# A change to a kernel

A Trainium2 kernel in Tile for eight cores. Each change is traced through the code before it is run; then its result is given, and at the end why.

## The inputs

From the reference program:

~~~python
D_MODEL = 1024
BATCH = 1
SEQ = 512
DEPTH = 2
HEAD_DIM = 64
ROPE_THETA = 10000.0
GRID_W = 64
EPS = 1e-6
NEG_INF = -1e30
A_HEADS = 8
A_KV_HEADS = 2
A_BLOCK = 128
LRU_WIDTH = 512
LRU_BLOCKS = 8
LRU_BLOCK_W = LRU_WIDTH // LRU_BLOCKS
LRU_C = 8.0
CONV_W = 4
CONV_LEFT = 2
C_HEADS = 8
C_KV_HEADS = 2
C_HALF_WINDOW = 128
C_BLOCK = 128
D_PATTERNS = ((128, 1), (512, 4), (2048, 16))
D_GROUPS = 3
D_HEADS = 4
D_BLOCK = 64
N_BRANCH = 4
MLP_HIDDEN = 4 * D_MODEL
IN_SIZES = (
    A_HEADS * HEAD_DIM, A_KV_HEADS * HEAD_DIM, A_KV_HEADS * HEAD_DIM,
    LRU_WIDTH, LRU_WIDTH,
    C_HEADS * HEAD_DIM, C_KV_HEADS * HEAD_DIM, C_KV_HEADS * HEAD_DIM,
    D_GROUPS * D_HEADS * HEAD_DIM, D_GROUPS * D_HEADS * HEAD_DIM, D_GROUPS * D_HEADS * HEAD_DIM,
    N_BRANCH * D_MODEL,
)
N_IN = sum(IN_SIZES)
kernel_name = "hybrid_parallel_gated_encoder"
_drawn_inputs = setup_float32
def setup_float32(seed: int = 0) -> dict:
    key = jax.random.key(0)
    ks = jax.random.split(key, 20)
    f32 = jnp.float32
    def nrm(k, shape, scale):
        return jax.random.normal(k, shape, f32) * scale
    a0 = jax.random.uniform(ks[9], (DEPTH, 2, LRU_WIDTH), f32, 0.9, 0.999)
    p = a0 ** (1.0 / LRU_C)
    lru_lambda = jnp.log(p) - jnp.log1p(-p)
    return {
        "x": nrm(ks[0], (BATCH, SEQ, D_MODEL), 1.0),
        "norm_mix_g": 1.0 + nrm(ks[1], (DEPTH, D_MODEL), 0.02),
        "w_in": nrm(ks[2], (DEPTH, D_MODEL, N_IN), D_MODEL ** -0.5),
        "gate_bias": nrm(ks[3], (DEPTH, N_BRANCH, D_MODEL), 0.02),
        "qk_norm_g": 1.0 + nrm(ks[4], (DEPTH, 2, HEAD_DIM), 0.02),
        "conv_w": nrm(ks[5], (DEPTH, CONV_W, LRU_WIDTH), CONV_W ** -0.5),
        "conv_b": nrm(ks[6], (DEPTH, LRU_WIDTH), 0.02),
        "lru_gate_w": nrm(ks[7], (DEPTH, 2, 2, LRU_BLOCKS, LRU_BLOCK_W, LRU_BLOCK_W), LRU_BLOCK_W ** -0.5),
        "lru_gate_b": nrm(ks[8], (DEPTH, 2, 2, LRU_WIDTH), 0.02),
        "lru_lambda": lru_lambda,
        "sink_logit": nrm(ks[10], (DEPTH, C_HEADS), 1.0),
        "w_proj_a": nrm(ks[11], (DEPTH, A_HEADS * HEAD_DIM, D_MODEL), (A_HEADS * HEAD_DIM) ** -0.5),
        "w_proj_b": nrm(ks[12], (DEPTH, LRU_WIDTH, D_MODEL), LRU_WIDTH ** -0.5),
        "w_proj_c": nrm(ks[13], (DEPTH, C_HEADS * HEAD_DIM, D_MODEL), (C_HEADS * HEAD_DIM) ** -0.5),
        "w_proj_d": nrm(ks[14], (DEPTH, D_HEADS * HEAD_DIM, D_MODEL), (D_HEADS * HEAD_DIM) ** -0.5),
        "w_out": nrm(ks[15], (DEPTH, D_MODEL, D_MODEL), D_MODEL ** -0.5),
        "norm_mlp_g": 1.0 + nrm(ks[16], (DEPTH, D_MODEL), 0.02),
        "w_mlp1": nrm(ks[17], (DEPTH, D_MODEL, MLP_HIDDEN), D_MODEL ** -0.5),
        "w_mlp2": nrm(ks[18], (DEPTH, MLP_HIDDEN, D_MODEL), MLP_HIDDEN ** -0.5),
        "norm_final_g": 1.0 + nrm(ks[19], (D_MODEL,), 0.02),
    }
def setup_float32(seed=0):
    import zlib
    import numpy as np
    out = dict(_drawn_inputs(seed))
    spreads = {}
    factors = {'gate_bias': 8.0,
     'qk_norm_g': 8.0,
     'lru_gate_b': 8.0,
     'sink_logit': 8.0,
     'norm_final_g': 2.871}
    for name, (base, spread) in spreads.items():
        noise = np.random.default_rng([zlib.crc32(name.encode()), seed]).standard_normal(out[name].shape)
        drawn = base * np.exp(spread * noise) if base else spread * noise
        out[name] = __import__('jax').numpy.asarray(drawn.astype(out[name].dtype))
    for name, factor in factors.items():
        out[name] = (out[name] * factor).astype(out[name].dtype)
    return out
def setup_inputs():
    return {k: jnp.asarray(v).astype(jnp.bfloat16) for k, v in setup_float32(0).items()}
~~~

## The kernel

This version passes the check below. Parts that the changes do not touch are left out, as marked.

~~~python
import numpy as np
import ml_dtypes
import concourse.bass as bass
from concourse import mybir
BF = mybir.dt.bfloat16
F32 = mybir.dt.float32
ALU = mybir.AluOpType
AF = mybir.ActivationFunctionType
AX = mybir.AxisListType
GROUPS = [list(range(8))]
CORES = ("core_a", "core_b", "hbm")
NEG = -1e30
# ... lines 13 to 33 left out
def _rope(pos, dim):
    inv = 10000.0 ** (-np.arange(0, dim, 2, dtype=np.float64) / dim)
    ang = pos.astype(np.float64)[:, None] * inv[None, :]
    return np.cos(ang).T, np.sin(ang).T
def _tables():
    t = np.arange(512)
    rc, rs = _rope(t // 64, 32)
    cc, cs = _rope(t % 64, 32)
    sc, ss = _rope(t, 64)
    a_c = np.concatenate([rc, rc, cc, cc], 0)
    a_s = np.concatenate([rs, rs, cs, cs], 0)
    s_c = np.concatenate([sc, sc], 0)
    s_s = np.concatenate([ss, ss], 0)
    def qk(c, s):
        return np.stack([np.concatenate([c * 0.125, c], 0), np.concatenate([s * 0.125, s], 0)], 1)
# ... lines 49 to 55 stand in the diff
        tt = np.concatenate([4 * i + q, 4 * i + 2 + q])
        pc, ps = s_c[:, tt], s_s[:, tt]
        c2, s2 = np.concatenate([pc, pc], 0), np.concatenate([ps, ps], 0)
        par.append(np.stack([c2 * 0.125, s2 * 0.125, c2, s2], 1))
    out["tab_d"] = np.stack(par, 0)
    def rot(kind):
        m = np.zeros((64, 64))
# ... lines 63 to 70 left out
    eye2 = np.eye(2)
    i2 = np.zeros((128, 128))
# ... lines 73 to 88 left out
    dd = i[:, None] - i[None, :]
# ... lines 90 to 92 left out
def kernel(tc, ins, outs):
# ... lines 94 to 96 left out
    V, S, G, T = nc.vector, nc.scalar, nc.gpsimd, nc.tensor
    tabs = {}
    for k, v in _tables().items():
        dt = np.float32 if k == "tab_a" else ml_dtypes.bfloat16
        tabs[k] = nc.inline_tensor(np.ascontiguousarray(v.astype(dt)), name=k)
    cpool = tc.tile_pool(name="const", bufs=1)
    wpool = tc.tile_pool(name="weights", bufs=1)
    apool = tc.tile_pool(name="acts", bufs=1)
# ... lines 105 to 108 left out
    with cpool as cp, wpool as wp, apool as ap, pmm as pm, pbig as pb, order:
        def ct(shape, dt, name):
            return cp.tile(list(shape), dt, name=name)
        def mm(shape=(128, 512), dt=F32, name="mm"):
            return pm.tile(list(shape), dt, name=name, tag="mm")
        def big():
            return pb.tile([128, 2, 512], F32, name="sbig", tag="sbig")
        def at(shape, dt, name, tag=None, bufs=None):
            return ap.tile(list(shape), dt, name=name, tag=tag or name, **({"bufs": bufs} if bufs else {}))
        def dep(later, first):
            tc.add_manual_dep(later.ins, first.ins.name, mybir.DependencyInfo(
# ... lines 120 to 124 left out
        mats = ct([128, 6, 128], BF, "mats")
        S.dma_start(out=mats[:], in_=tabs["mats"][:, :, :])
        gmix = ct([128, 2, 512], BF, "gmix")
        for h in range(2):
            nc.sync.dma_start(out=gmix[64 * h:64 * h + 64, :, :],
                              in_=ins["norm_mix_g"][:, 512 * h:512 * h + 512].unsqueeze(0).broadcast_to([64, 2, 512]))
        ident, _, blk, i2, _, r_s = (mats[:, j, :] for j in range(6))
        W = []
        w_in = ins["w_in"]
        for l in range(2):
            W.append({
                "in": wp.tile([128, 8, 1600], BF, name=f"win{l}"),
                "ab": wp.tile([128, 8, 128], BF, name=f"wab{l}"),
                "cd": wp.tile([128, 8, 128], BF, name=f"wcd{l}"),
            })
        hd, kv, dh, gd = pid * 64, (pid // 4) * 64, (pid // 2) * 64, pid * 128
        GATE = [(1088 + 128 * b, 128, 4864 + 1024 * b, gd) for b in range(4)]
        WIN = [
# ... lines 143 to 151 stand in the diff
        pend = []
        def queue_in(l, a=0, b=None):
            wv = w_in[l].rearrange("(k p) c -> p k c", p=128)
            for dst, n, base, step in WIN[a:b]:
                pend.append((W[l]["in"][:, :, dst:dst + n], wv[:, :, bass.ds(step + base, n)]))
        def queue_proj(l):
            for key, lo, nm in (("ab", 0, "w_proj_a"), ("ab", 64, "w_proj_b"), ("cd", 0, "w_proj_c")):
                pend.append((W[l][key][lo:lo + 64, :, :], ins[nm][l].rearrange("(r p) c -> p r c", p=64)))
            pend.append((W[l]["cd"][64:128, 0:4, :], ins["w_proj_d"][l].rearrange("(r p) c -> p r c", p=64)))
        def queue_rest(l):
# ... lines 162 to 164 left out
            for t, nm, step in ((wo, "w_out", 2), (w1, "w_mlp1", 4), (w2, "w_mlp2", 2)):
                src = ins[nm][l].rearrange("(k p) c -> p k c", p=128)
                for k in range(0, t.shape[1], step):
                    pend.append((t[:, k:k + step, :], src[:, k:k + step, :]))
            W[l].update(wo=wo, w1=w1, w2=w2)
        def load(n, after=None):
            for j in range(min(n, len(pend))):
                dst, src = pend.pop(0)
                d = nc.sync.dma_start(out=dst, in_=src)
                if after is not None and j == 0:
                    dep(d, after)
        ident32 = ct([128, 128], F32, "ident32")
        V.tensor_copy(ident32[:], mats[:, 0, :])
        pair = ct([128, 128], F32, "pair")
        V.tensor_copy(pair[:], mats[:, 1, :])
        vraw = ct([NVEC, 128], BF, "vraw")
        V.memset(vraw[:], 0.0)
        vec = ct([128, NVEC], F32, "vec")
        def vload(key, off, n, src, lo=0, hi=128):
            r0 = VEC[key] + off
            pend.append((vraw[r0:r0 + n, lo:hi], src))
        def vecs(key, n):
            return vec[:, VEC[key]:VEC[key] + n]
# ... lines 188 to 193 stand in the diff
            for d in range(2):
                vload("lgb", 2 * l, 2, ins["lru_gate_b"][l, d], 64 * d, 64 * d + 64)
        vload("lam", 0, 2, ins["lru_lambda"].rearrange("l d c -> l (d c)"))
# ... lines 197 to 207 stand in the diff
        msk0 = ct([128, 2, 512], BF, "msk0")
        msk12 = ct([128, 4, 128], BF, "msk12")
        sinkr = ct([128, 2], BF, "sinkr")
        pend.append((tab_c[:], tabs["tab_c"][:, :, :]))
        for l in range(2):
            for d in range(2):
                pend.append((gw[:, l, :, d, :], ins["lru_gate_w"][l, d, :, 0].rearrange("g c e -> c g e")))
        pend.append((tab_a[:], tabs["tab_a"][:, :, :]))
# ... lines 216 to 222 stand in the diff
        pend.append((msk0[:], tabs["mask_0"][bass.ds(par, 1)].rearrange("o p b t -> p (o b) t")))
        pend.append((msk12[:], tabs["mask_12"][:, :, :]))
        queue_in(0, 18)
        phase1 = len(pend)
        queue_proj(0)
        queue_rest(0)
        queue_in(1)
        queue_proj(1)
        def col(val, name):
            t = ct([128, 1], F32, name)
            V.memset(t[:], val)
            return t
# ... lines 235 to 241 stand in the diff
        sink = ct([128, 2], F32, "sink")
        lgbh = ct([128, 4], F32, "lgbh")
# ... lines 244 to 250 stand in the diff
            T.transpose(pv[:], vraw[:], mats[0:NVEC, 0, 0:NVEC])
            V.tensor_copy(vec[:], pv[:])
            V.tensor_copy(ra[:], mats[:, 4, :])
            V.tensor_scalar(lgbh[:], vecs("lgb", 4), 0.5, None, op0=ALU.mult)
            V.tensor_scalar(gbh[:], vecs("gbias", 8), 0.5, None, op0=ALU.mult)
            lam = vecs("lam", 2)
            spa = at([128, 2], F32, "spa")
            spb = at([128, 2], F32, "spb")
            S.activation(spa[:], lam, AF.Abs)
            S.activation(spa[:], spa[:], AF.Exp, scale=-1.0)
            S.activation(spa[:], spa[:], AF.Ln, bias=1.0)
            V.tensor_scalar(spb[:], lam, -1.0, 0.0, op0=ALU.mult, op1=ALU.max)
            V.tensor_tensor(spa[:], spa[:], spb[:], op=ALU.add)
# ... lines 264 to 272 stand in the diff
                incs = []
                for j, (dst, src, kw) in enumerate(parts):
                    incs.append(cc.remote_dma_broadcast_einops(dst, src, remote_sem=cc.sems[j], **kw))
                for j, (dst, src, kw) in enumerate(parts):
                    cc.wait_inc(cc.sems[j], incs[j], acquire=[dst])
        def warm(n):
            ps = mm(name="warm")
            for _ in range(n):
                T.matmul(ps[:], ident, gmix[:, 0, :], start=True, stop=True)
        REP = dict(repeat="R p f -> S p R f")
        REPK = dict(repeat="R p k t -> S p k R t")
        HALF = (slice(0, 256), slice(256, 512))
        KO = [(c, i, 4 * (i // 2) + 2 * c + i % 2) for c in range(2) for i in range(4)]
        def sumsq(x, parts):
            ssq = at([128, 2], F32, "ssq")
            for c, sl in enumerate(parts):
                junk = at([128, 512], BF, "junk", tag="sq")
                S.activation(junk[:, sl], x[:, sl], AF.Square, accum_out=ssq[:, c:c + 1])
            ps = mm((128, 1), F32, "ps_ssq")
# ... lines 292 to 294 left out
        def rstd_of(x, parts=HALF):
            ps = sumsq(x, parts)
# ... lines 297 to 304 left out
        def mix_gather(l, x):
# ... lines 306 to 311 left out
            pt = mm((128, 4, 128), F32, "pt")
# ... lines 313 to 316 left out
            hn = [at([128, 4, 8, 64], BF, f"hn{c}") for c in range(2)]
# ... lines 318 to 320 left out
            mark = V.tensor_copy(v4(hi[0][:]), hq(pt, 0))
# ... lines 322 to 332 left out
        def mlp_gather(l):
            pt = mm((128, 4, 128), F32, "pt")
# ... lines 335 to 337 left out
            hn = [at([128, 4, 8, 64], BF, f"hn{c}") for c in range(2)]
# ... lines 339 to 344 left out
            ps = sumsq(xres, HALF)
# ... lines 346 to 351 left out
        L, R = slice(0, 64), slice(64, 128)
        def layer(l, x):
            win, wab, wcd = W[l]["in"], W[l]["ab"], W[l]["cd"]
            hn, hl, mark = mix_gather(l, x)
# ... lines 356 to 359 left out
            def pace(n, ins_):
                load(n, ins_)
            def proj(c0, n, name, src=None):
                ps = mm((n, 512), F32, name)
                for c, i, k in KO:
                    T.matmul(ps[:], win[:, k, c0:c0 + n], hn[c][:, i, :], start=(c == 0 and i == 0), stop=(c == 1 and i == 3))
                return ps
            def proj_par(c0, n, name):
                ps = mm((n, 256), F32, name)
                for c, i, k in KO:
                    mv = hn[c][:, i, :].rearrange("p (i b q) -> p q b i", b=2, q=2)[:, bass.ds(ppar, 1)].rearrange("p q b i -> p (q b) i")
                    T.matmul(ps[:], win[:, k, c0:c0 + n], mv, start=(c == 0 and i == 0), stop=(c == 1 and i == 3))
                return ps
            def accum(ps, c0, src, cs, first, last, n=128):
                for c in cs:
                    for i in range(4):
                        k = 4 * (i // 2) + 2 * c + i % 2
                        T.matmul(ps[:], win[:, k, c0:c0 + n], src[c][:, i, :], start=(first and c == 0 and i == 0), stop=(last and c == 1 and i == 3))
            bxy, qkc = mm(name="bxy"), mm(name="qkc")
            accum(bxy, 256, hn, (0,), True, False)
# ... lines 380 to 386 stand in the diff
            gy = y2
            G.tensor_tensor(y2[R], yv[R], yv[R], op=ALU.mult)
            G.tensor_scalar(y2[R], y2[R], 0.044715, 1.0, op0=ALU.mult, op1=ALU.add)
            G.tensor_tensor(y2[R], y2[R], yv[R], op=ALU.mult)
            def rope(ps, cs, sn, outs_):
                n, f = ps.shape[0], ps.shape[1]
                t = at([n, f], BF, "re", bufs=2)
                S.activation(t[:], ps[:], AF.Copy)
                a1 = at([n, f], BF, "rope1", bufs=2)
                G.tensor_tensor(a1[:], t[:], cs, op=ALU.mult)
                def turn():
                    pr = mm((n, f), F32, "rot")
                    T.matmul(pr[:], r_s[0:n, 0:n], t[:], start=True, stop=True)
                    def fin():
                        a2_ = at([n, f], BF, "rope2")
                        V.tensor_tensor(a2_[:], pr[:], sn, op=ALU.mult)
                        res = []
                        for nm, sl in outs_:
                            o = at([sl.stop - sl.start, f], BF, nm)
                            V.tensor_tensor(o[:], a1[sl, :], a2_[sl, :], op=ALU.add)
                            res.append(o)
                        return res
# ... lines 409 to 423 stand in the diff
                T.matmul(psg[:], gw[:, l, g].rearrange("p d e -> p (d e)"), xc[0:64, :], start=True, stop=True)
# ... lines 425 to 467 stand in the diff
                d = at([128, n, 128], BF, name)
# ... lines 469 to 506 stand in the diff
            S.activation(ka[R], t1[R], AF.Copy)
            S.activation(qa[L], t1[L], AF.Copy)
# ... lines 509 to 523 stand in the diff
            nma = at([128, 4], F32, "nma")
            pa = at([128, 4, 512], BF, "pa")
            la = at([128, 4], F32, "la")
            sa = []
            for n2 in range(2):
                sp = big()
                sa.append(sp)
                h2_ = slice(2 * n2, 2 * n2 + 2)
                for u_ in range(2):
                    ns = slice(256 * n2 + 128 * u_, 256 * n2 + 128 * u_ + 128)
                    T.matmul(sp[:, u_, :], qa[:, ns], ka[:], start=True, stop=False)
# ... lines 535 to 575 stand in the diff
                    S.activation(pct[:, n, 0:m], pt[:, 0:m], AF.Copy)
            def val_c(n):
                kbs = kbs_of(n)
                for j, kb in enumerate(kbs):
# ... lines 580 to 601 stand in the diff
            for b in range(2):
                bs = slice(128 * b, 128 * b + 128)
                for g in range(2):
                    gs = slice(64 * g, 64 * g + 64)
# ... lines 606 to 627 stand in the diff
                if n % 2:
# ... lines 629 to 647 stand in the diff
                for kb in range(4):
# ... lines 649 to 662 stand in the diff
                    T.matmul(pod[R, b, :], v12[:, b, 64 * g:64 * g + 64], pd1[:, b, g, :], start=(g == 0), stop=False)
                for kb in range(4):
                    T.matmul(pod[R, b, I0[kb]:I0[kb] + 64], vs[:, kb, 2, :], pd0[:, kb, b, :], start=False, stop=(kb == 3))
            yd = at([128, 256], BF, "yd", tag="vt")
            V.tensor_copy(yd[R, :], pod[R].rearrange("p b i -> p (b i)"))
            psh = mm(name="hsum")
# ... lines 669 to 680 stand in the diff
                (ycd[L], yc[:], REP),
                (yab[L], ya[:], REP),
                (ycd[R, :, 0:256], yd[R, :], REP),
                (yab[R], yb[R, :], REP),
            ])
            mt = at([128, 4, 512], BF, "mt", tag="pa")
            def merge(pairs):
                ps = {b: mm(name="pj") for b in pairs}
                for r in range(8):
                    for b in pairs:
                        wt, yt = (wab, yab) if b < 2 else (wcd, ycd)
                        s = (L, R, L, R)[b]
                        if b < 3:
                            T.matmul(ps[b][:], wt[s, r, :], yt[s, r, :], start=(r == 0), stop=(r == 7))
                        elif r < 4:
                            mv = yt[s, 2 * r:2 * r + 2, 0:256].rearrange("p q (b i) -> p i b q", b=2)
                            T.matmul(ps[b][:], wt[s, r, :], mv, start=(r == 0), stop=(r == 3))
                for b in pairs:
                    V.scalar_tensor_tensor(mt[:, b, :], gt[:, b, :], 1.0, ps[b][:], op0=ALU.add, op1=ALU.mult)
# ... lines 700 to 709 stand in the diff
            a2a = dict(rearrange="R p S f -> S p R f")
            exchange([mr[:]], [(mr[:], mg[:].rearrange("p (s f) -> p s f", s=8), a2a)])
            pso = mm(name="pso")
            wo = W[l]["wo"]
            for r in range(8):
                for hh in range(2):
                    T.matmul(pso[64 * hh:64 * hh + 64, :], mr[:, r, :], wo[:, r, 512 * hh:512 * hh + 512], start=(r == 0), stop=(r == 7))
            V.scalar_tensor_tensor(xres[:], pso[:], 0.5, xres[:], op0=ALU.mult, op1=ALU.add)
            if l == 1:
                load(100)
                gfin16 = at([128, 512], BF, "gfin16", tag="kl")
                W[1]["gfin"] = gfin16
                for h in range(2):
                    nc.sync.dma_start(out=gfin16[64 * h:64 * h + 64, :],
                                      in_=ins["norm_final_g"][512 * h:512 * h + 512].unsqueeze(0).broadcast_to([64, 512]))
            h2, r2 = mlp_gather(l)
            w1, w2 = W[l]["w1"], W[l]["w2"]
            hid = at([128, 4, 512], BF, "hid", tag="pat")
            pm1 = [mm(name="m1") for _ in range(4)]
            for c in range(2):
                for j in range(4):
                    for i in range(4):
# ... lines 732 to 740 stand in the diff
            for c in range(2):
                ms, mrv = msb[:, c], mrb[:, c]
                for s2 in range(4):
                    ps = mm((128, 2, 256), F32, "m2")
                    for u_ in range(2):
                        t0 = 64 * (2 * s2 + u_)
                        for j in range(4):
                            for hh in range(2):
                                o = 512 * hh + 256 * c
                                T.matmul(ps[64 * hh:64 * hh + 64, u_, :], hid[:, j, t0:t0 + 64], w2[:, j, o:o + 256], start=(j == 0), stop=(j == 3))
                    if s2 % 2:
                        mark = V.tensor_copy(ms[:, 2 * s2:2 * s2 + 2, :], ps[:])
                    else:
                        mark = S.activation(ms[:, 2 * s2:2 * s2 + 2, :], ps[:], AF.Copy)
                    pace(1, mark)
                parts.append((mrv, ms, a2a))
# ... lines 757 to 767 left out
        fin = at([128, 512], BF, "fin", tag="mg")
# ... lines 769 to 775 left out
~~~

## The check

Each version is built for the chip and then run in the instruction-level simulator with its race detector on. The run must end, and the outputs must be finite and agree with the reference within bounds. A version can fail by a data race, a semaphore race, a deadlock, NaN or inf, wrong values, a read of memory that it has not written, or a refusal by the build. The simulator fills memory that was never written with NaN and refuses most reads of bytes that still belong to an earlier tile. Tile gives a tile its slot at its first write; tiles of one tag take their slots in the order in which the code first writes them, while other ready work may be reordered; a deadlock over slots is found when the kernel is built.

## Change 1, to the kernel above

~~~diff
--- before.py
+++ after.py
@@ -49,7 +49,9 @@
     out = {}
     out["tab_a"] = qk(a_c, a_s)
     out["tab_c"] = qk(s_c, s_s)
-    out["tab_k0"] = np.stack([s_c, s_s], 1)
+    kc_ = np.concatenate([sc, sc], 0).T.reshape(4, 128, 64)
+    ks_ = np.concatenate([-ss, ss], 0).T.reshape(4, 128, 64)
+    out["tab_k0"] = np.stack([kc_, ks_], 0).transpose(2, 0, 1, 3)
     i = np.arange(128)
     par = []
     for q in range(2):
@@ -143,9 +145,9 @@
             (256, 64, 768, hd), (320, 64, 1280, hd),
             (128, 64, 1792, hd), (192, 64, 2304, kv),
             (0, 64, 0, hd), (64, 64, 512, kv), GATE[0],
-            (640, 64, 3328, dh),
+            (576, 64, 3328, dh),
             (384, 64, 640, kv), (448, 64, 2432, kv), (512, 64, 4096, dh),
-            (576, 64, 2560, dh), (704, 64, 2816, dh), (768, 64, 3072, dh),
+            (640, 64, 2560, dh), (704, 64, 2816, dh), (768, 64, 3072, dh),
             (832, 64, 3584, dh), (896, 64, 3840, dh),
             (960, 64, 4352, dh), (1024, 64, 4608, dh), GATE[1], GATE[2], GATE[3],
         ]
@@ -188,6 +190,7 @@
         queue_in(0, 0, 2)
         vload("qkg", 0, 2, ins["qk_norm_g"].rearrange("l j d -> l (j d)"))
         vload("convw", 0, 8, ins["conv_w"].rearrange("l j c -> (l j) c"), 0, 64)
+        vload("convw", 0, 8, ins["conv_w"].rearrange("l j c -> (l j) c"), 64, 128)
         vload("convb", 0, 2, ins["conv_b"][:, :], 0, 64)
         vload("convb", 0, 2, ins["conv_b"][:, :], 64, 128)
         for l in range(2):
@@ -197,11 +200,11 @@
         vload("gbias", 0, 8, ins["gate_bias"].rearrange("l b c -> (l b) c"))
         vload("gnorm", 0, 16, ins["norm_mlp_g"].rearrange("l (k c) -> (l k) c", c=128))
         queue_in(0, 2, 7)
-        load(18)
+        load(19)
         gw = ct([64, 2, 2, 2, 64], BF, "gw")
         tab_a = ct([128, 2, 512], F32, "tab_a")
         tab_c = ct([128, 2, 512], BF, "tab_c")
-        tk0 = ct([64, 2, 512], BF, "tk0")
+        tk0 = ct([128, 2, 4, 64], BF, "tk0")
         par = pid % 2
         td = ct([128, 4, 256], BF, "td")
         mskc = ct([128, 640], BF, "mskc")
@@ -216,7 +219,7 @@
         queue_in(0, 7, 8)
         pend.append((mskc[:], tabs["mask_c"][:, :]))
         queue_in(0, 8, 11)
-        pend.append((tk0[:], tabs["tab_k0"][:, :, :]))
+        pend.append((tk0[:], tabs["tab_k0"][:, :, :, :]))
         pend.append((sinkr[:], ins["sink_logit"].rearrange("l o -> o l").broadcast_to([128, 2])))
         pend.append((td[:], tabs["tab_d"][bass.ds(par, 1)].rearrange("o p a t -> p (o a) t")))
         queue_in(0, 11, 18)
@@ -235,7 +238,7 @@
         tiny = col(1e-30, "tiny")
         lnhalf = col(float(np.log(0.5)), "lnhalf")
         epsc = col(EPS, "epsc")
-        xpad = ct([64, 516], BF, "xpad")
+        xpad = ct([128, 516], BF, "xpad")
         V.memset(xpad[:], 0.0)
         ppar = T.partition_id() % 2
         ra = ct([128, 128], F32, "ra")
@@ -244,7 +247,7 @@
         gbh = ct([128, 8], F32, "gbh")
         sp4 = ct([128, 2], F32, "sp4")
         sp4n = ct([128, 2], F32, "sp4n")
-        dg = ct([64, 2, 4, 128], BF, "dg")
+        dg = ct([128, 2, 2, 128], BF, "dg")
         convw, convb, qkg = vecs("convw", 8), vecs("convb", 2), vecs("qkg", 2)
         def derive():
             pv = mm((128, NVEC), BF, "pv")
@@ -264,9 +267,11 @@
             V.tensor_scalar(sp4[:], spa[:], 4.0, None, op0=ALU.mult)
             V.tensor_scalar(sp4n[:], spa[:], -4.0, None, op0=ALU.mult)
             for l in range(2):
-                for j in range(4):
-                    w = convw[0:64, 4 * l + j:4 * l + j + 1]
-                    V.tensor_scalar(dg[:, l, j, 0:64], mats[0:64, 0, 0:64], w, None, op0=ALU.mult)
+                for j in range(2):
+                    for s_ in range(2):
+                        p_ = slice(64 * s_, 64 * s_ + 64)
+                        w = convw[p_, 4 * l + j + 2 * s_:4 * l + j + 2 * s_ + 1]
+                        V.tensor_scalar(dg[p_, l, j, 0:64], mats[p_, 0, p_], w, None, op0=ALU.mult)
                     V.tensor_copy(dg[:, l, j, 64:128], dg[:, l, j, 0:64])
         def exchange(dst_all, parts):
             with tc.collective(replica_groups=GROUPS, shared_outs=dst_all, sems=len(parts)) as cc:
@@ -380,7 +385,8 @@
             accum(qkc, 128, hn, (0,), True, False)
             accum(bxy, 256, hn, (1,), False, True)
             accum(qkc, 128, hn, (1,), False, True)
-            S.activation(xpad[:, 2:514], bxy[0:64, :], AF.Copy)
+            S.activation(xpad[L, 2:514], bxy[L, :], AF.Copy)
+            V.tensor_copy(xpad[R, 0:512], bxy[L, :])
             yv = at([128, 512], BF, "yv")
             S.activation(yv[R, :], bxy[R, :], AF.Copy)
             y2 = at([128, 512], BF, "y2")
@@ -409,15 +415,14 @@
                     return fin
                 return turn
             psc = mm(name="conv")
-            for t in range(4):
-                T.matmul(psc[:], dg[:, l, t, :], xpad[:, t:t + 512], start=(t == 0), stop=(t == 3))
+            for t in range(2):
+                T.matmul(psc[:], dg[:, l, t, :], xpad[:, t:t + 512], start=(t == 0), stop=(t == 1))
             turn = rope(qkc, tab_c[:, 0, :], tab_c[:, 1, :], [("qc", L), ("kc", R)])
             xc = at([128, 512], BF, "xc")
             S.activation(xc[:], psc[:], AF.Identity, bias=convb[:, l:l + 1])
-            fin = turn()
             psa = mm(name="qka")
             accum(psa, 0, hn, (0, 1), True, False)
-            qc, kc = fin()
+            qc, kc = turn()()
             th = []
             for g in range(2):
                 psg = mm(name="lg")
@@ -425,43 +430,49 @@
                 tg = at([128, 512], F32, f"tg{g}")
                 S.activation(tg[:], psg[:], AF.Tanh, scale=0.5, bias=lgbh[:, 2 * l + g:2 * l + g + 1])
                 th.append(tg)
+            a = at([128, 512], F32, "lru_a")
+            S.activation(a[:], th[0][:], AF.Exp, scale=sp4n[:, l:l + 1], bias=sp4n[:, l:l + 1])
+            a2 = at([128, 512], F32, "lru_a2")
+            G.tensor_tensor(a2[:], a[:], a[:], op=ALU.mult)
+            ty = at([128, 512], F32, "lru_t")
+            S.activation(ty[:], th[0][:], AF.Tanh, scale=sp4[:, l:l + 1], bias=sp4[:, l:l + 1])
             accum(psa, 0, hl, (0, 1), False, True)
+            V.scalar_tensor_tensor(a2[:], a2[:], 1.0, ty[:], op0=ALU.add, op1=ALU.mult)
             sq = at([128, 512], BF, "sq")
             S.activation(sq[:], psa[:], AF.Square)
             qs = at([128, 512], F32, "qs")
             S.activation(qs[:], psa[:], AF.Copy, scale=qkg[:, l:l + 1])
-            a = at([128, 512], F32, "lru_a")
-            S.activation(a[:], th[0][:], AF.Exp, scale=sp4n[:, l:l + 1], bias=sp4n[:, l:l + 1])
-            ty = at([128, 512], F32, "lru_t")
-            mark = S.activation(ty[:], th[0][:], AF.Tanh, scale=sp4[:, l:l + 1], bias=sp4[:, l:l + 1])
-            pace(0, mark)
             S.activation(y2[R], y2[R], AF.Tanh, scale=0.7978845608028654)
-            g0 = mm(name="gps")
-            accum(g0, 1088, hn, (0, 1), True, True)
+            t1 = at([128, 512], F32, "t1")
+            G.tensor_tensor(t1[:], qs[:], tab_a[:, 0, :], op=ALU.mult)
+            vs = at([128, 4, 3, 64], BF, "vs")
+            kt = at([128, 4, 64], BF, "kt")
+            vps = []
+            def values(n2):
+                ps = mm((128, 2, 256), F32, "vps")
+                for u_ in range(2):
+                    n = 2 * n2 + u_
+                    for c, i, k in KO:
+                        T.matmul(ps[:, u_, :], hn[c][:, i, 128 * n:128 * n + 128], win[:, k, 384:640], start=(c == 0 and i == 0), stop=(c == 1 and i == 3))
+                vps.append(ps)
+            def values_out(n2):
+                n_ = slice(2 * n2, 2 * n2 + 2)
+                S.activation(vs[:, n_].rearrange("p n b e -> p n (b e)"), vps[n2][:, :, 0:192], AF.Copy)
+                return S.activation(kt[:, n_], vps[n2][:, :, 192:256], AF.Copy)
+            values(0)
             pss = mm(name="pss")
             T.matmul(pss[:], blk, sq[:], start=True, stop=True)
             prt = mm(name="rota")
             T.matmul(prt[:], ra[:], qs[:], start=True, stop=True)
-            gt = at([128, 4, 512], BF, "gt")
-            def gate_act(b, ps):
-                return S.activation(gt[:, b, :], ps, AF.Tanh, scale=0.5, bias=gbh[:, 4 * l + b:4 * l + b + 1])
-            pace(3, gate_act(0, g0[:]))
-            t1 = at([128, 512], F32, "t1")
-            G.tensor_tensor(t1[:], qs[:], tab_a[:, 0, :], op=ALU.mult)
+            S.activation(a2[:], a2[:], AF.Ln, bias=tiny[:])
+            rs = at([128, 512], F32, "rs")
+            S.activation(rs[:], pss[:], AF.Ln, scale=1.0 / 64, bias=epsc[:])
+            pace(1, S.activation(rs[:], rs[:], AF.Exp, scale=-0.5))
             V.scalar_tensor_tensor(gy[R], y2[R], 1.0, yv[R], op0=ALU.add, op1=ALU.mult)
             V.tensor_tensor(qs[:], prt[:], tab_a[:, 1, :], op=ALU.mult)
             V.tensor_tensor(t1[:], t1[:], qs[:], op=ALU.add)
-            a2 = at([128, 512], F32, "lru_a2", tag="tg0")
-            G.tensor_tensor(a2[:], a[:], a[:], op=ALU.mult)
-            rs = at([128, 512], F32, "rs")
-            S.activation(rs[:], pss[:], AF.Ln, scale=1.0 / 64, bias=epsc[:])
-            S.activation(rs[:], rs[:], AF.Exp, scale=-0.5)
             if l == 0:
                 V.tensor_copy(sink[:], sinkr[:])
-            def negmax(mx, n, name):
-                t = at([128, n], F32, name)
-                V.tensor_scalar(t[:], mx[:], -1.0, None, op0=ALU.mult)
-                return t
             def recip_diag(ls, n, name):
                 ri = at([128, n], F32, name + "r")
                 V.reciprocal(ri[:], ls[:])
@@ -469,38 +480,37 @@
                 for j in range(n):
                     V.tensor_scalar(d[:, j, :], ident, ri[:, j:j + 1], None, op0=ALU.mult)
                 return d
+            def kbs_of(n):
+                return [kb for kb in (n - 1, n, n + 1) if 0 <= kb < 4]
             mcx = at([128, 4], F32, "mcx")
+            nmc = at([128, 4], F32, "nmc")
             pc = at([128, 4, 384], BF, "pc")
             lc = at([128, 4], F32, "lc")
             sc = []
             for n2 in range(2):
-                base = 128 * n2
                 sp = big()
                 sc.append(sp)
                 for u_ in range(2):
                     n = 2 * n2 + u_
-                    mo = (256, 128, 128, 0)[n]
-                    T.matmul(sp[:, u_, 0:384], ident, mskc[:, mo:mo + 384], start=True, stop=False)
-                    T.matmul(sp[:, u_, 0:384], qc[:, 128 * n:128 * n + 128], kc[:, base:base + 384], start=False, stop=True)
-                V.tensor_reduce(mcx[:, 2 * n2:2 * n2 + 2], sp[:, :, 0:384], axis=AX.X, op=ALU.max)
-            V.tensor_scalar(mcx[:], mcx[:], sink[:, l:l + 1], None, op0=ALU.max)
-            nmc = negmax(mcx, 4, "nmc")
+                    kbs = kbs_of(n)
+                    w_ = 128 * len(kbs)
+                    T.matmul(sp[:, u_, 0:w_], qc[:, 128 * n:128 * n + 128], kc[:, 128 * kbs[0]:128 * kbs[0] + w_], start=True, stop=False)
+                    edge = [kb for kb in kbs if kb != n]
+                    for kb in edge:
+                        mo = 128 * (kb - n) + 256
+                        o = 128 * (kb - kbs[0])
+                        T.matmul(sp[:, u_, o:o + 128], ident, mskc[:, mo:mo + 128], start=False, stop=(kb == edge[-1]))
+                    V.tensor_reduce(mcx[:, n:n + 1], sp[:, u_, 0:w_], axis=AX.X, op=ALU.max)
+            values(1)
+            V.tensor_scalar(nmc[:], mcx[:], sink[:, l:l + 1], -1.0, op0=ALU.max, op1=ALU.mult)
             V.tensor_tensor(t1[:], t1[:], rs[:], op=ALU.mult)
-            k0p = proj(640, 64, "k0ps")
-            vs = at([128, 4, 3, 64], BF, "vs")
-            def values(n2):
-                ps = mm((128, 2, 192), F32, "vps")
-                for u_ in range(2):
-                    n = 2 * n2 + u_
-                    for c, i, k in KO:
-                        T.matmul(ps[:, u_, :], hn[c][:, i, 128 * n:128 * n + 128], win[:, k, 384:576], start=(c == 0 and i == 0), stop=(c == 1 and i == 3))
-                return S.activation(vs[:, 2 * n2:2 * n2 + 2].rearrange("p n b e -> p n (b e)"), ps[:], AF.Copy)
+            values_out(0)
             es = at([128, 4], F32, "es")
             S.activation(es[:], nmc[:], AF.Exp, bias=sink[:, l:l + 1])
             def exp_c(n):
-                return S.activation(pc[:, n, :], sc[n // 2][:, n % 2, 0:384], AF.Exp, bias=nmc[:, n:n + 1], accum_out=lc[:, n:n + 1])
+                w_ = 128 * len(kbs_of(n))
+                return S.activation(pc[:, n, 0:w_], sc[n // 2][:, n % 2, 0:w_], AF.Exp, bias=nmc[:, n:n + 1], accum_out=lc[:, n:n + 1])
             exp_c(0)
-            mark = exp_c(1)
             qa = at([128, 512], BF, "qa")
             ka = at([128, 512], BF, "ka")
             kl = at([64, 512], BF, "kl")
@@ -509,15 +519,22 @@
             G.tensor_copy(ka[L], ka[R])
             V.tensor_tensor(kl[:], t1[R], ka[R], op=ALU.subtract)
             V.tensor_tensor(qa[R], t1[L], qa[L], op=ALU.subtract)
-            pace(2, mark)
+            pace(2, exp_c(1))
             exp_c(2)
-            exp_c(3)
-            turn = rope(k0p, tk0[:, 0, :], tk0[:, 1, :], [("k0", L)])
-            pace(3, values(0))
-            fin = turn()
-            pace(2, values(1))
-            (k0,) = fin()
-            V.scalar_tensor_tensor(a2[:], a2[:], 1.0, ty[:], op0=ALU.add, op1=ALU.mult)
+            pace(1, exp_c(3))
+            q0p = proj_par(640, 64, "q0ps")
+            q12p = proj_par(704, 128, "q12ps")
+            pace(2, values_out(1))
+            ka1 = at([128, 4, 64], BF, "ka1", tag="rope1", bufs=2)
+            G.tensor_tensor(ka1[:], kt[:], tk0[:, 0], op=ALU.mult)
+            ka2 = at([128, 4, 64], BF, "ka2", tag="rope2")
+            V.tensor_tensor(ka2[:].rearrange("p n (h e) -> p n h e", h=2), kt[:].rearrange("p n (h e) -> p n h e", h=2)[:, :, ::-1, :],
+                            tk0[:, 1].rearrange("p n (h e) -> p n h e", h=2), op=ALU.mult)
+            V.tensor_tensor(kt[:], ka1[:], ka2[:], op=ALU.add)
+            sr = at([128, 512], BF, "sr", tag="lru_t")
+            S.activation(sr[:], a2[:], AF.Exp, scale=0.5, bias=lnhalf[:])
+            xs = at([128, 512], BF, "xs")
+            G.tensor_tensor(xs[:], xc[:], sr[:], op=ALU.mult)
             V.tensor_tensor(lc[:], lc[:], es[:], op=ALU.add)
             dc = recip_diag(lc, 4, "dc")
             ma = at([128, 4], F32, "ma")
@@ -535,41 +552,42 @@
                     T.matmul(sp[:, u_, :], qa[L, ns], kl[:], start=False, stop=True)
                 V.tensor_reduce(ma[:, h2_], sp[:], axis=AX.X, op=ALU.max)
                 V.tensor_scalar(nma[:, h2_], ma[:, h2_], -1.0, None, op0=ALU.mult)
-            turn = rope(proj_par(576, 64, "q0ps"), td[L, 0, :], td[L, 1, :], [("q0", L)])
+            turn = rope(q0p, td[L, 0, :], td[L, 1, :], [("q0", L)])
             B_ = slice(0, 128)
-            q12p = proj_par(704, 128, "q12ps")
-            (q0,) = turn()()
-            S.activation(a2[:], a2[:], AF.Ln, bias=tiny[:])
-            sr = at([128, 512], BF, "sr", tag="lru_t")
-            S.activation(sr[:], a2[:], AF.Exp, scale=0.5, bias=lnhalf[:])
-            xs = at([128, 512], BF, "xs")
-            G.tensor_tensor(xs[:], xc[:], sr[:], op=ALU.mult)
-            turn = rope(q12p, td[:, 0, :], td[:, 1, :], [("q12", B_)])
+            turn2 = rope(q12p, td[:, 0, :], td[:, 1, :], [("q12", B_)])
+            fin = turn()
+            fin2 = turn2()
+            (q0,) = fin()
+            (q12,) = fin2()
             k12p = proj_par(832, 128, "k12ps")
-            (q12,) = turn()()
+            vtp = proj_par(960, 128, "vtps")
             def exp_a(n):
                 return S.activation(pa[:, n, :], sa[n // 2][:, n % 2, :], AF.Exp, bias=nma[:, n:n + 1], accum_out=la[:, n:n + 1])
             exp_a(0)
-            mark = exp_a(1)
-            pace(3, mark)
+            pace(2, exp_a(1))
             turn = rope(k12p, td[:, 2, :], td[:, 3, :], [("k12", B_)])
-            vtp = proj_par(960, 128, "vtps")
-            (k12,) = turn()()
+            exp_a(2)
+            pace(2, exp_a(3))
             vt = at([128, 256], BF, "vt")
             S.activation(vt[:], vtp[:], AF.Copy)
-            exp_a(2)
-            pace(3, exp_a(3))
+            u = th[1]
+            V.scalar_tensor_tensor(u[:], th[1][:], 1.0, xs[:], op0=ALU.add, op1=ALU.mult)
+            pkt = mm((64, 4, 128), BF, "pkt")
+            for n in range(4):
+                T.transpose(pkt[:, n, :], kt[:, n, :], ident)
+            k0 = at([64, 512], BF, "k0")
+            V.tensor_copy(k0[:], pkt[:].rearrange("p n t -> p (n t)"))
+            fin = turn()
+            (k12,) = fin()
+            da = recip_diag(la, 4, "da")
+            h = at([128, 512], BF, "lru_h", tag="xs")
             pct = at([128, 4, 3, 128], BF, "pct")
             poc = mm((64, 512), F32, "poc")
-            def kbs_of(n):
-                return [kb for kb in (n - 1, n, n + 1) if 0 <= kb < 4]
             def turn_c(n):
-                base = 0 if n < 2 else 1
                 m = len(kbs_of(n))
                 pt = mm((128, 3, 128), F32, "ptp")
-                for j, kb in enumerate(kbs_of(n)):
-                    o = 128 * (kb - base)
-                    T.matmul(pt[:, j, :], pc[:, n, o:o + 128], dc[:, n, :], start=True, stop=True)
+                for j in range(m):
+                    T.matmul(pt[:, j, :], pc[:, n, 128 * j:128 * j + 128], dc[:, n, :], start=True, stop=True)
                 if n % 2:
                     V.tensor_copy(pct[:, n, 0:m], pt[:, 0:m])
                 else:
@@ -580,22 +598,14 @@
                     T.matmul(poc[:, 128 * n:128 * n + 128], vs[:, kb, 1, :], pct[:, n, j, :], start=(j == 0), stop=(j == len(kbs) - 1))
             turn_c(0)
             turn_c(1)
-            v12 = at([128, 2, 128], BF, "v12")
-            ps = mm((128, 2, 128), BF, "v12ps")
-            for b in range(2):
-                T.transpose(ps[:, b, :], vt[:, 128 * b:128 * b + 128], ident)
-            V.tensor_copy(v12[:], ps[:])
             md = at([128, 2], F32, "md")
             md2 = at([128, 2], F32, "md2")
+            nmd = at([128, 2], F32, "nmd")
             s0 = big()
             for b in range(2):
                 T.matmul(s0[:, b, :], ident, msk0[:, b, :], start=True, stop=False)
                 T.matmul(s0[:, b, :], q0[:, 128 * b:128 * b + 128], k0[:], start=False, stop=True)
             V.tensor_reduce(md[:], s0[:], axis=AX.X, op=ALU.max)
-            val_c(0)
-            turn_c(2)
-            val_c(1)
-            turn_c(3)
             s1 = big()
             for g in range(2):
                 T.matmul(s1[:, g, 0:256], ident, msk12[:, 2 * g:2 * g + 2, :], start=True, stop=False)
@@ -606,22 +616,16 @@
                     T.matmul(s1[:, g, bs], q12[gs, bs], k12[gs, bs], start=False, stop=(b == 1))
             V.tensor_reduce(md2[:], s1[:, :, 0:256].rearrange("p g (b i) -> p b g i", b=2), axis=AX.XY, op=ALU.max)
             V.tensor_tensor(md[:], md[:], md2[:], op=ALU.max)
-            nmd = negmax(md, 2, "nmd")
-            da = recip_diag(la, 4, "da")
-            val_c(2)
-            val_c(3)
+            V.tensor_scalar(nmd[:], md[:], -1.0, None, op0=ALU.mult)
+            turn_c(2)
+            val_c(0)
+            val_c(1)
             ld = at([128, 2], F32, "ld")
             ld2 = at([128, 2], F32, "ld2")
-            p0 = at([128, 2, 512], BF, "p0", tag="pc")
+            p0 = at([128, 2, 512], BF, "p0", tag="tg0")
             p12 = at([128, 2, 2, 128], BF, "p12")
-            for b in range(2):
-                S.activation(p0[:, b, :], s0[:, b, :], AF.Exp, bias=nmd[:, b:b + 1], accum_out=ld[:, b:b + 1])
-                mark = S.activation(p12[:, b], s1[:, :, 128 * b:128 * b + 128], AF.Exp, bias=nmd[:, b:b + 1], accum_out=ld2[:, b:b + 1])
-            pace(2, mark)
-            yc = at([64, 512], BF, "yc")
-            V.tensor_copy(yc[:], poc[:])
             pat = at([128, 4, 4, 128], BF, "pat")
-            for n in range(4):
+            def turn_a(n):
                 pt = mm((128, 4, 128), F32, "ptp")
                 for kb in range(4):
                     T.matmul(pt[:, kb, :], pa[:, n, 128 * kb:128 * kb + 128], da[:, n, :], start=True, stop=True)
@@ -629,19 +633,37 @@
                     V.tensor_copy(pat[:, n], pt[:])
                 else:
                     S.activation(pat[:, n], pt[:], AF.Copy)
-            u = th[1]
-            V.scalar_tensor_tensor(u[:], th[1][:], 1.0, xs[:], op0=ALU.add, op1=ALU.mult)
-            V.tensor_tensor(ld[:], ld[:], ld2[:], op=ALU.add)
-            dd = recip_diag(ld, 2, "dd")
-            h = at([128, 512], BF, "lru_h", tag="xs")
-            V.tensor_tensor_scan(h[0:64, :], a[0:64, :], u[0:64, :], 0.0, op0=ALU.mult, op1=ALU.add)
-            gA = big()
-            def gate_mm(b, ps):
-                for c, i, k in KO:
-                    T.matmul(ps, win[:, k, 1088 + 128 * b:1216 + 128 * b], hn[c][:, i, :], start=(c == 0 and i == 0), stop=(c == 1 and i == 3))
+            def exp_d(b):
+                S.activation(p0[:, b, :], s0[:, b, :], AF.Exp, bias=nmd[:, b:b + 1], accum_out=ld[:, b:b + 1])
+                return S.activation(p12[:, b], s1[:, :, 128 * b:128 * b + 128], AF.Exp, bias=nmd[:, b:b + 1], accum_out=ld2[:, b:b + 1])
+            turn_a(0)
+            turn_c(3)
+            turn_a(1)
+            exp_d(0)
+            val_c(2)
+            val_c(3)
+            turn_a(2)
+            turn_a(3)
+            exp_d(1)
+            yc = at([64, 512], BF, "yc")
+            S.activation(yc[:], poc[:], AF.Copy)
+            v12 = at([128, 2, 128], BF, "v12")
+            ps = mm((128, 2, 128), BF, "v12ps")
+            for b in range(2):
+                T.transpose(ps[:, b, :], vt[:, 128 * b:128 * b + 128], ident)
+            V.tensor_copy(v12[:], ps[:])
             poa = mm((64, 512), F32, "poa")
             for kb in range(4):
                 T.matmul(poa[:], vs[:, kb, 0, :], pat[:, :, kb, :], start=(kb == 0), stop=(kb == 3))
+            V.tensor_tensor(ld[:], ld[:], ld2[:], op=ALU.add)
+            dd = recip_diag(ld, 2, "dd")
+            V.tensor_tensor_scan(h[0:64, :], a[0:64, :], u[0:64, :], 0.0, op0=ALU.mult, op1=ALU.add)
+            gt = at([128, 4, 512], BF, "gt")
+            def gate(b):
+                ps = proj(1088 + 128 * b, 128, "gps")
+                return S.activation(gt[:, b, :], ps[:], AF.Tanh, scale=0.5, bias=gbh[:, 4 * l + b:4 * l + b + 1])
+            ya = at([64, 512], BF, "ya")
+            S.activation(ya[:], poa[:], AF.Copy)
             pt0 = mm((128, 4, 2, 64), F32, "ptp")
             pt1 = mm((128, 2, 2, 128), F32, "ptp")
             for b in range(2):
@@ -649,14 +671,12 @@
                     T.matmul(pt0[:, kb, b, :], p0[:, b, 128 * kb:128 * kb + 128], dd[:, b, I0[kb]:I0[kb] + 64], start=True, stop=True)
                 for g in range(2):
                     T.matmul(pt1[:, b, g, :], p12[:, b, g, :], dd[:, b, :], start=True, stop=True)
-            ya = at([64, 512], BF, "ya")
-            S.activation(ya[:], poa[:], AF.Copy)
             pd0 = at([128, 4, 2, 64], BF, "pd0")
             S.activation(pd0[:], pt0[:], AF.Copy)
             pd1 = at([128, 2, 2, 128], BF, "pd1")
             V.tensor_copy(pd1[:], pt1[:])
             V.tensor_tensor_scan(h[64:128, ::-1], a[64:128, ::-1], u[64:128, ::-1], 0.0, op0=ALU.mult, op1=ALU.add)
-            gate_mm(1, gA[:, 0, :])
+            pace(2, gate(0))
             pod = mm((128, 2, 128), F32, "pod")
             for b in range(2):
                 for g in range(2):
@@ -669,12 +689,8 @@
             T.matmul(psh[R, :], i2[:, R], h[:], start=True, stop=True)
             yb = at([128, 512], BF, "yb")
             V.scalar_tensor_tensor(yb[R, :], psh[R, :], 0.5, gy[R, :], op0=ALU.mult, op1=ALU.mult)
-            gate_mm(2, gA[:, 1, :])
-            gB = mm(name="gps")
-            gate_mm(3, gB[:])
-            pace(2, gate_act(1, gA[:, 0, :]))
-            pace(2, gate_act(2, gA[:, 1, :]))
-            pace(2, gate_act(3, gB[:]))
+            for b in range(1, 4):
+                pace(2, gate(b))
             yab = at([128, 8, 512], BF, "yab", tag="b1")
             ycd = at([128, 8, 512], BF, "ycd", tag="b2")
             exchange([yab[:], ycd[:]], [
@@ -700,10 +716,9 @@
             m01 = at([128, 512], F32, "m01", tag="rs")
             merge((2, 3))
             G.tensor_tensor(m01[:], mt[:, 2, :], mt[:, 3, :], op=ALU.add)
-            merge((0,))
+            merge((0, 1))
             V.tensor_tensor(m01[:], m01[:], mt[:, 0, :], op=ALU.add)
-            merge((1,))
-            warm(10)
+            warm(8)
             mg = at([128, 512], BF, "mg")
             V.tensor_tensor(mg[:], m01[:], mt[:, 1, :], op=ALU.add)
             mr = at([128, 8, 64], BF, "mr")
@@ -732,9 +747,11 @@
                         k = 4 * (i // 2) + 2 * c + i % 2
                         T.matmul(pm1[j][:], w1[:, k, 128 * j:128 * j + 128], h2[c][:, i, :], start=(c == 0 and i == 0), stop=(c == 1 and i == 3))
             for j in range(4):
-                rl = at([128, 512], F32, "relu", tag=("tg0", "tg1")[j % 2])
-                S.activation(rl[:], pm1[j][:], AF.Relu)
-                pace(2, V.tensor_tensor(hid[:, j, :], rl[:], rl[:], op=ALU.mult))
+                rl = at([128, 512], F32, "relu", tag=("lru_a2", "tg1")[j % 2])
+                for sl in HALF if j == 3 else (slice(0, 512),):
+                    S.activation(rl[:, sl], pm1[j][:, sl], AF.Relu)
+                    mark = V.tensor_tensor(hid[:, j, sl], rl[:, sl], rl[:, sl], op=ALU.mult)
+                pace(2, mark)
             parts = []
             msb = at([128, 2, 8, 256], BF, "msb", tag="b1")
             mrb = at([128, 2, 8, 256], BF, "mrb", tag="b2")
~~~

### Trace

1. Hunks in order.
 - `tab_k0` becomes token-major; `tk0` becomes [128,2,4,64].
 - `WIN`: columns 576 and 640 swap (k0, q0).
 - A second `convw` vload, and `load(19)`.
 - `xpad` and `dg` grow to 128 partitions; `derive` fills two row halves; the conv runs two taps.
 - LRU steps move up and `lru_a2` gets its own tag.
 - `values` gives 256 columns; `kt` is new; gate 0 moves late.
 - C scores are packed, mask on edge blocks only; `nmc` is fused.
 - k0 is rotated token-major, then transposed through `pkt`.
 - q0, q12, k12, vt are reordered; `turn_a`, `exp_d`, `gate` are new; `p0` takes tag `tg0`; `gA` goes.
 - `merge((0, 1))`, `warm(8)`, relu tag and halves, pace counts.

2. Does the table match its use? `sc` is (32,512), so the concat is (64,512), `.T` (512,64), reshaped (4,128,64). The stack is (2,4,128,64), transposed to (128,2,4,64), equal to `tk0`. Row p, block n holds position 128n+p, and `values` puts token 128n+p on partition p. The DMA indexes four dims. Closed.

3. Weight columns: `win[:, k, 384:640]` holds 384 (v of A), 448 (v of C), 512 (v0), 576 (base 3328, k0). `vs` takes 0:192, `kt` takes 192:256. q0 reads 640:704 with base 2560. `WIN` has 21 entries; index 7 is k0, 8 to 10 are the values, 11 is q0. Every reader moved with its column.

4. First loads: 2 (in), qkg 1, convw 2, convb 2, lgb 4, lam 1, gbias 1, gnorm 1, in 5: 19. `load(19)` drains exactly these.

5. Conv by hand. `xpad[L, 2:514]` and `xpad[R, 0:512]` both hold x. With j=0, output s gets L: x[s-2] with weight 0, R: x[s] with weight 2. With j=1, L: x[s-1] weight 1, R: x[s+1] weight 3. At s=511, R reads column 512, still zero from the memset; at s=0, L reads zero. `w = convw[p_, 4 * l + j + 2 * s_...]` matches, and rows 64:128 of `vec` now come from the added vload. `mats[p_, 0, p_]` is an identity block in both halves. The copy from `bxy[L, :]` to `xpad[R]` is one PSUM input on VectorE, which may read PSUM; ScalarE's reads of the same bank are ordered by Tile's bank tracking. Closed.

6. LRU: `a2 = a*a` on G, then `(a2+1)*ty` on V, then Ln, then Exp into `sr`. `sr` takes tag `lru_t` after `ty` has its last read in that V line. `th[0]` is last read by the `a` and `ty` activations, so `p0` (2*512*2 = 2048 bytes, the same as 512 F32) follows safely in `tg0`. `relu` in `lru_a2` comes after Ln and Exp. `u` is last read by the scans, before `relu` takes `tg1`. `xs` is read by `u`, and `h` takes the slot afterwards. No slot is claimed early.

7. C scores. n=0: kbs [0,1], w_=256, edge [1], mo=384, o=128. n=1: three blocks, edges 0 and 2, mo 128 and 384. n=3: kbs [2,3], edge [2], mo=128, o=0. The old offsets agree: n=3 had mo=0 at base 128, so kb=2 sat at 128. The dropped diagonal mask is harmless with a half window of 128. Is a mask matmul with `start=False` an add? The first matmul sets the bits over 0:w_, so it adds, per the Trainium skill's page on PSUM. The diagonal columns get no `stop=True`; that page says `last_mm` has no effect on hardware.
 `pc` is written 0:w_, and `turn_c` reads `128 * j` for j < m, exactly the written part. `mcx` has all four columns written before `nmc`; es = exp(sink - max) as before.

8. k0 rope: the swapped halves times [-s, s] give -x2*s and x1*s, the rotation by halves; the lines defining `r_s` are left out. The reversed operand has dims n, h (step -32), e: three free dims, both SBUF inputs starting at partition 0. `kt` is added in place from two other tiles. Transposes: [128,64] BF into `pkt[:, n, :]` [64,128] BF, 256 contiguous bytes each, total 1024 bytes in one bank; even, unit step. `k0` gets all 512 columns before `s0`. G touches only SBUF operands (`kt`, `tk0`, `ka1`).

9. Could the `mm` slots deadlock? The bufs line is left out; `pm1` holds four, and `sbig` needs two slots of two banks, so four slots of one bank fit the eight. First writes: bxy, qkc, conv, qka, rot, lg, lg, vps0, pss, rota, vps1, q0ps, q12ps, rot, rot, k12ps, vtps, pkt, rot.
 - At vps1: vps0, pss, rota are live; pss and rota are read by rs and qs, independent of later PE work.
 - At q0ps and q12ps: `values_out(0)` is already emitted; vps1 needs only `values_out(1)`. Three live.
 - At the two rots: q0ps and q12ps are read by the `re` copies already emitted; vps1 likewise.
 - `poc` is first written at `val_c(0)`, after three ptp tiles, each with its own reader emitted. It stays until `yc`; meanwhile the turn tiles pass, each with its own reader emitted.
 - poa, two ptp and gps: `ya`, `pd0`, `pd1` precede `gate(0)`.
 Every reader that frees a slot is printed before the next claimant.

10. `sbig`: sc0, sc1, sa0, sa1, s0, s1. `exp_c(0..3)` precede the sa writes; `exp_a(0..3)` precede s0. `exp_d` reads s0 and s1 afterwards. `re` and `rope1` have two buffers: q0 and q12 are open together, and ka1's reader (the `kt` add) comes first. `rope2` has one: fin() writes and reads it before fin2(). `vt` is transposed before `yd` takes its tag.

11. Do fewer paced loads leave weights unwritten? Before merge: 1+2+1+2+2+2+2+6 = 18, against 24. After phase1 the queue is proj 4, wo 4, w1 2, w2 2, in(1) 21, proj(1) 4 = 37. By merge 18 are out, wo included; the MLP adds 8+8, total 34. All of layer 1's `win` takes 12+21 = 33. That holds by one, and proj(1)'s last three leave early in layer 1's 18. Where phase1's own 26 entries are loaded is left out; the name suggests that one load covers them. If layer 1's rest follows, 3+4 wo are inside 18.

12. D and A: `da` is made after `exp_a(3)`; `turn_a(n)` writes all four `pat` slices before poa. `ld` adds after both `exp_d`. `val_c(n)` follows `turn_c(n)` each time. `merge((0, 1))` writes mt 0 and 1 before their adds. The half relus of j=3 cover 0:512. Space: +2048 (lru_a2) +512 (kt) -1024 (dg) -1024 (tk0) = +512 bytes, small.

13. Nothing found fails. The riskiest access is layer 1's `win` read after fewer paced loads, closed by 34 pops against 33, given phase1 loaded beforehand; the next is `kt` through `pkt` into `k0`, closed by the four-trip transpose loop. The forecast is a pass, with the unseen load line as the main doubt.

Verdict before the run: it passes the check (chance of passing: 83 in 100).

### Result

The version passed the check.

## Why change 1 passed

A near version deadlocked:

~~~text
concourse.bass_interp.DeadlockException: Deadlock detected!
Tile lru_t_370 (needed by I-371, InstActivation from kernel.py::438) is waiting for a slot of tag 'tg0' of pool 'acts' (bufs=1); all of that tag's slots are held by tg0_360.
If the tiles on a line above must be live at the same time, raise bufs= for their tag or give some of them another tag.
Core 0, ins I-380, InstTensorScalarPtr from kernel.py::440 deadlocked waiting for instruction I-371, InstActivation from kernel.py::438 to complete in instruction I-380
Core 0, ins I-382, InstActivation from kernel.py::442 deadlocked waiting for instruction I-371, InstActivation from kernel.py::438 to start in instruction I-382
[cut]
~~~

From that version to this one:

~~~diff
--- before.py
+++ after.py
@@ -435,5 +435,5 @@
             a2 = at([128, 512], F32, "lru_a2")
             G.tensor_tensor(a2[:], a[:], a[:], op=ALU.mult)
-            ty = at([128, 512], F32, "lru_t", tag="tg0")
+            ty = at([128, 512], F32, "lru_t")
             S.activation(ty[:], th[0][:], AF.Tanh, scale=sp4[:, l:l + 1], bias=sp4[:, l:l + 1])
             accum(psa, 0, hl, (0, 1), False, True)
@@ -532,5 +532,5 @@
                             tk0[:, 1].rearrange("p n (h e) -> p n h e", h=2), op=ALU.mult)
             V.tensor_tensor(kt[:], ka1[:], ka2[:], op=ALU.add)
-            sr = at([128, 512], BF, "sr")
+            sr = at([128, 512], BF, "sr", tag="lru_t")
             S.activation(sr[:], a2[:], AF.Exp, scale=0.5, bias=lnhalf[:])
             xs = at([128, 512], BF, "xs")
~~~

The place where the near version broke is the slot of `ty`. `S.activation(ty[:], th[0][:], AF.Tanh, ...)` reads `th[0]`, which lies in tag `tg0`, and writes `ty` in the same instruction.

The rule comes from the message and from how slots are released: with `bufs=1`, a tile gets a slot only after the holder's accessors have finished. A writer that also reads the holder therefore waits for itself.

The near version wrote `ty = at([128, 512], F32, "lru_t", tag="tg0")`. Its message names `lru_t_370` as waiting, needed by I-371, with the slot held by `tg0_360`, which is `th[0]`. I-380, the `V.scalar_tensor_tensor` that reads `ty`, waits for I-371 to complete. I-382, most likely the following `AF.Square` on ScalarE, waits for I-371 to start.

Here `ty = at([128, 512], F32, "lru_t")` has its own tag, so both operands can be live. `sr` takes that tag safely: its `AF.Exp` reads `a2`, which already depends on the `V` line that last reads `ty`. `p0` takes `tg0` much later, after the two activations that read `th[0]`, and neither of those writes `tg0`. The build finds this deadlock, so it gives no program.

On a chip. No chip run of this version is shown, and a pass in the simulator leaves that open.

The trace in hindsight. The forecast was right. Step 6 decided it: it places the last reads of `th[0]` in the `a` and `ty` activations, and puts `sr` into `lru_t` after the last read of `ty`. It does not say outright that `ty` must stay out of `tg0`, and step 13 named the `win` loads as the riskiest access instead.

The recounts hold: 19 first loads, 26 in phase one, 18 paced against 24, 34 pops against 33, and +512 bytes.

Step 9's four `mm` slots, step 11's phase-one load, step 8's reading of `r_s` and step 7's dropped diagonal mask rest on left-out lines. The pass settles those doubts, that of the slots at the build and the others for the simulator only.

To carry over. When a change moves a tile's tag in a pool with one slot per tag, check whether the tile's first writer also reads the tile that holds that slot. If it does, the instruction waits for its own completion.
